# A change to a kernel

A Trainium2 kernel in raw Bass. Each change is traced through the code before it is run; then its result is given, and at the end why.

## The inputs

From the reference program:

~~~python
D_MODEL = 1024
BATCH = 1
SEQ = 256
DEPTH = 2
N_A_LAYERS = DEPTH // 2
N_B_LAYERS = DEPTH - N_A_LAYERS
N_DENSE = (DEPTH + 1) // 2
N_MOE = DEPTH // 2
RMS_EPS = 1e-6
A_HEADS = 4
A_INNER = D_MODEL
A_HEAD_DIM = A_INNER // A_HEADS
A_CONV = 4
A_CHUNK = 64
B_HEADS = 16
B_HEAD_DIM = D_MODEL // B_HEADS
B_KV_GROUPS = 4
B_REP = B_HEADS // B_KV_GROUPS
CMP_LEN = 32
CMP_STRIDE = 16
CMP_HIDDEN = 256
SEL_BLOCK = 64
SEL_TOPN = 16
WINDOW = 512
NSA_Q_BLOCK = 32
FORCED_SCORE = 1e4
FFN_DENSE = 2816
N_EXPERTS = 8
TOP_K = 2
FFN_EXPERT = 3584
FFN_TOKEN_BLOCK = 128
kernel_name = "yoco_mlstm_nsa_moe_block"
_drawn_inputs = setup_inputs
def setup_inputs(seed: int = 0) -> dict:
    key = jax.random.key(seed)
    ks = jax.random.split(key, 24)
    f32 = jnp.float32
    def nrm(k, shape, s):
        return jax.random.normal(k, shape, f32) * s
    D = D_MODEL
    HD = B_HEADS * B_HEAD_DIM
    GD = B_KV_GROUPS * B_HEAD_DIM
    i_bias = nrm(ks[4], (N_A_LAYERS, A_HEADS), 0.1)
    f_bias = jnp.linspace(3.0, 6.0, A_HEADS, dtype=f32)[None, :] + nrm(ks[5], (N_A_LAYERS, A_HEADS), 0.1)
    return {
        "x": nrm(ks[0], (BATCH, SEQ, D), 1.0),
        "norm_mix": 1.0 + nrm(ks[1], (DEPTH, D), 0.02),
        "norm_ffn": 1.0 + nrm(ks[2], (DEPTH, D), 0.02),
        "a_w_in": nrm(ks[3], (N_A_LAYERS, D, 4 * A_INNER + 2 * A_HEADS), D ** -0.5),
        "a_b_gate": jnp.concatenate([i_bias, f_bias], axis=-1),
        "a_conv": nrm(ks[6], (N_A_LAYERS, A_CONV, 2 * A_INNER), A_CONV ** -0.5),
        "a_norm_h": 1.0 + nrm(ks[7], (N_A_LAYERS, A_INNER), 0.02),
        "a_w_out": nrm(ks[8], (N_A_LAYERS, A_INNER, D), A_INNER ** -0.5),
        "norm_kv": 1.0 + nrm(ks[9], (D,), 0.02),
        "b_w_kv": nrm(ks[10], (D, 6 * GD), D ** -0.5),
        "b_cmp_pos": nrm(ks[11], (CMP_LEN, 2, B_HEAD_DIM), 0.02),
        "b_cmp_w1": nrm(ks[12], (2, CMP_LEN * B_HEAD_DIM, CMP_HIDDEN), (CMP_LEN * B_HEAD_DIM) ** -0.5),
        "b_cmp_w2": nrm(ks[13], (2, CMP_HIDDEN, B_HEAD_DIM), CMP_HIDDEN ** -0.5),
        "b_w_q": nrm(ks[14], (N_B_LAYERS, D, HD + 3 * B_HEADS), D ** -0.5),
        "b_b_gate": nrm(ks[15], (N_B_LAYERS, 3 * B_HEADS), 0.02),
        "b_w_out": nrm(ks[16], (N_B_LAYERS, HD, D), HD ** -0.5),
        "f_w_gu": nrm(ks[17], (N_DENSE, D, 2 * FFN_DENSE), D ** -0.5),
        "f_w_down": nrm(ks[18], (N_DENSE, FFN_DENSE, D), FFN_DENSE ** -0.5),
        "m_router": nrm(ks[19], (N_MOE, D, N_EXPERTS), D ** -0.5),
        "m_w_gu": nrm(ks[20], (N_MOE, N_EXPERTS, D, 2 * FFN_EXPERT), D ** -0.5),
        "m_w_down": nrm(ks[21], (N_MOE, N_EXPERTS, FFN_EXPERT, D), FFN_EXPERT ** -0.5),
        "norm_final": 1.0 + nrm(ks[22], (D,), 0.02),
    }
def setup_inputs(seed=0):
    import zlib
    import numpy as np
    out = dict(_drawn_inputs(seed))
    spreads = {}
    factors = {'norm_kv': 2.724, 'b_cmp_pos': 3.321, 'b_b_gate': 5.025, 'norm_final': 2.824}
    for name, (base, spread) in spreads.items():
        noise = np.random.default_rng([zlib.crc32(name.encode()), seed]).standard_normal(out[name].shape)
        drawn = base * np.exp(spread * noise) if base else spread * noise
        out[name] = __import__('jax').numpy.asarray(drawn.astype(out[name].dtype))
    for name, factor in factors.items():
        out[name] = (out[name] * factor).astype(out[name].dtype)
    return out
~~~

## The kernel

This version passes the check below. Parts that the changes do not touch are left out, as marked.

~~~python
import concourse.bass as bass
from concourse import mybir
from contextlib import ExitStack
P = 128
D, T = 1024, 256
NT, KD = T // P, D // P
HA, DA = 4, 256
HB, DB, G, R = 16, 64, 4, 4
NC_, CL, CS = 15, 32, 16
CH = 256
FD, NE, FE = 2816, 8, 3584
EPS = 1e-6
# ... lines 13 to 17 left out
UP_SLOTS, DOWN_SLOTS = 28, 14
JOB_SLOTS = UP_SLOTS + DOWN_SLOTS
PAIRS, PAIRS_MAX = NE // 2, NE // 2 + 4
CAP_B = 64
# ... lines 22 to 24 left out
AHEAD = 3
SC = 4
TURN = 4
# ... lines 28 to 36 left out
def trunk(nc, x, packed, wts, moe, norm_ffn1, norm_final, out):
# ... lines 38 to 60 left out
    sg, sg_at = sb("sg", [P, NT, 512])
    av, _ = sb("av", [P, NT, 512])
# ... lines 63 to 65 left out
    ident, _ = sb("ident", [P, P])
# ... lines 67 to 132 left out
    sgt, _ = sb("sgt", [P, 2, 4 * CAP_B], F32, pk_at)
    avt, _ = sb("avt", [P, 2, 4 * CAP_B], F32, pk_at + 8 * CAP_B * 4)
    fold, _ = sb("fold", [P, CAP_B], F32, tri_at)
    assert edge[0] <= nc.sbuf_usable_end, edge[0]
    B = [ctx.enter_context(nc.psum_tensor(f"bank{i}", [P, 512], F32)) for i in range(8)]
    def sem(name):
        return ctx.enter_context(nc.semaphore(name))
# ... lines 140 to 150 left out
    s_y, s_xu = sem("y_ready"), sem("x_updated")
# ... lines 152 to 175 left out
    s_lg, s_le, s_lex = sem("logits"), sem("logits_shifted"), sem("logits_exp")
    s_selm, s_rank, s_tab = sem("chosen"), sem("ranked"), sem("jobs_ready")
    s_sel, s_gs, s_sgc = sem("one_hot"), sem("places"), sem("places_copied")
    s_ga, s_gr, s_gt = sem("gathered"), sem("gathered_copied"), sem("gathered_transposed")
# ... lines 180 to 186 stand in the diff
    Q_SLOT = (57, 58, 63, 64)
    def job_slot(e, s):
        return moe[e, s, :, :].rearrange("e p n -> p (e n)")
    def weights(buf, n, b):
# ... lines 191 to 203 left out
            engine.wait_ge(s_used, n + 1)
    def up_slot(c, h, u, paired):
        return (3 if paired else 2) * (2 * c + h) + u
    def column(job):
        return slice(job, job + 1) if isinstance(job, int) else bass.ds(job, 1)
    def down_slot(d, paired):
        return 3 * d + 2 if paired else d
    block = ctx.enter_context(nc.Block())
    @block.sync
    def _(sp):
        def load(n, src, base=0, off=0):
            if base or n >= RAW:
                sp.wait_ge(s_used, off + n - RAW + 1)
            sp.dma_start(raw[:, n % RAW, :], src).then_inc(landed[n % RAW], 16)
# ... lines 218 to 226 left out
        def phase_loads(i, first, up, down):
            n = first
            for d in range(DOWN_SLOTS):
                if up is not None:
                    for u in range(2):
                        load(n, job_slot(bass.ds(up, 1), 2 * d + u), 1, i * (2 * JOB_SLOTS))
# ... lines 233 to 255 left out
    def _(pool):
# ... lines 257 to 262 left out
        step(g.memset(ident[:], 0.0))
        step(g.affine_select(out=ident[:], in_=ident[:], compare_op=ALU.not_equal, fill=1.0, base=0,
# ... lines 265 to 312 left out
        pool.wait_ge(s_xu, 8)
# ... lines 314 to 334 left out
    def _(act):
        a = nc.scalar.activation
        done = [0]
        def split_to(m):
            while done[0] <= min(m, N0 - 1 + TURN):
# ... lines 340 to 343 left out
                a(w_hi[:, n % SPLIT, :], raw[:, n % RAW, :], ACT.Copy).then_inc(s_hi, 1)
                done[0] += 1
        def split_half(n, second):
# ... lines 347 to 350 left out
            a(w_hi[:, n % SPLIT, w], raw[:, n % RAW, w], ACT.Copy).then_inc(s_hi if second else s_hh, 1)
            if second:
                done[0] += 1
        def square(i, t, updates=None, dst=xn):
            if updates is not None:
                act.wait_ge(s_xu, updates + 2 * (t + 1))
            else:
                act.wait_ge(s_x[t], 16)
            a(dst[:, t, :], xs[:, t, :], ACT.Square, accum_out=stats[:, 4 * i + t:4 * i + t + 1]).then_inc(s_sq, 1)
# ... lines 360 to 369 left out
        def ht_high(p, gain, base, dst=ht_hi, banks=(0, 1, 2, 3)):
# ... lines 371 to 379 left out
        a(ws_hi[:, :, 0:WS], pk[:, C_WS:C_END].rearrange("p (k n) -> p k n", k=KD), ACT.Copy).then_inc(s_wshi, 1)
# ... lines 381 to 387 left out
        def em_rows():
# ... lines 389 to 391 left out
            a(small[:, 16:32], B[5][:, 0:16], ACT.Copy).then_inc(s_colc, 1)
# ... lines 393 to 409 left out
        for c in range(2):
            split_to(V0 + 2 * c + 1 + AHEAD)
            for t in range(NT):
                tile_ready(act, s_v, c, t, V0 + 2 * c + 1)
                a(va[:, t, 2 * c:2 * c + 2, 0:DA], B[2 + t - 2 * c][:, :].rearrange("p (h d) -> p h d", h=2),
                  ACT.Copy).then_inc(s_vc, 1)
# ... lines 416 to 449 left out
        def act_high(bank, dst, n):
            act.wait_ge(s_tp, n)
            a(dst, bank, ACT.Copy).then_inc(s_tph, 1)
# ... lines 453 to 455 left out
        for c in range(6):
# ... lines 457 to 459 left out
            for t in range(NT):
# ... lines 461 to 464 left out
                a(sg[:, t, 0:width], B[t][:, 0:width], ACT.Silu, scale=stats[:, 6 + t:7 + t]).then_inc(s_silu, 1)
# ... lines 466 to 473 left out
        for i in range(4):
            split_to(KV0 + i + AHEAD)
            act.wait_ge(s_used, KV0 + i + 1)
            bank = B[4 + i % 2]
            lower = bank[0:64, :].rearrange("p (b t) -> p b t", b=2)
            if i < 2:
                a(ct[0:64, i, 0::2, :], lower, ACT.Copy).then_inc(s_kva, 1)
                a(ct[64:128, i, 0::2, 0:T - 1], lower[:, :, 1:T], ACT.Copy).then_inc(s_kva, 1)
            else:
                a(kt[0:64, i - 2, 0::2, :], lower, ACT.Copy).then_inc(s_kva, 1)
                a(kt[64:128, i - 2, 0::2, :], lower, ACT.Copy).then_inc(s_kva, 1)
            if i == 2:
                act.wait_ge(s_xf, 2)
                act.wait_ge(s_const, 3)
                a(xc_hi[:], xf[:], ACT.Copy).then_inc(s_xch, 1)
# ... lines 489 to 495 left out
        for c in range(2):
            split_to(W10 + 2 * c + 1 + AHEAD)
            act.wait_ge(s_used, W10 + 2 * c + 2)
            a(hid[:, c, :], B[6 + c][0:G * NC_, 0:CH], ACT.Silu).then_inc(s_hid, 1)
        act.wait_ge(s_sf, 1)
        a(sc[0:WS, 2, 0:T], B[2][0:WS, 0:T], ACT.Copy).then_inc(s_sfc, 1)
        q_copied(2)
        act.wait_ge(s_hidt, 1)
        a(hidt[:].rearrange("p c h n -> p (c h n)"), B[4][:, 0:4 * G * NC_], ACT.Copy).then_inc(s_hidc, 1)
# ... lines 505 to 508 left out
        a(kc[:, 0:G * NC_], B[5][:, 0:G * NC_], ACT.Copy).then_inc(s_kc, 1)
        for r in range(R):
            a(vbd[32 * r:32 * r + NC_, :, r * DB:(r + 1) * DB],
              B[6][0:NC_, 0:G * DB].rearrange("p (g d) -> p g d", g=G), ACT.Copy).then_inc(s_kc, 1)
        split_to(BO0 + 1)
        def v_copied(i):
            act.wait_ge(s_used, VV0 + i + 1)
            a(vv[:, :, i, :], B[4 + i][:, :].rearrange("p (t d) -> p t d", t=2), ACT.Copy).then_inc(s_kva, 2)
# ... lines 517 to 519 left out
        def cmp_t(t):
            act.wait_ge(s_ct, t + 1)
            a(pct[:, cmp_tile(t), :], B[7][:, :], ACT.Copy).then_inc(s_ctc, 1)
# ... lines 523 to 528 left out
        def head_t(n):
# ... lines 530 to 534 left out
            a(ptg[grp % 2][:, 0:blocks, n % R, :], B[(3, 6)[n % 2]][:, 0:blocks * P].rearrange("p (b q) -> p b q", b=blocks),
              ACT.Copy).then_inc(s_atc, 1)
        def group_high(grp):
            t, g = ORDER[grp]
            act.wait_ge(s_av, grp + 1)
            for odd in range(2):
                a(ht_hi[64 * odd:64 * odd + 64, 2 * g:2 * g + 2, t * P:(t + 1) * P],
                  B[4 + grp % 2][0:64, :].rearrange("p (k o q) -> p o k q", k=2, o=2)[:, odd, :, :],
                  ACT.Copy).then_inc(s_aoh, 1)
        head_exp(0)
        for n in range(2 * HB):
            first = sc[:, n % SC, 0:P * (head(n)[0] + 1)]
            act.wait_ge(s_cf, n + 1)
            a(first, first, ACT.Copy, scale=coef[:, 0, n:n + 1]).then_inc(s_sca, 1)
# ... lines 549 to 568 left out
        def gained_high(t):
            act.wait_ge(s_hgx, t + 1)
            a(hg_hi[:, t, :], xn[:, t, :], ACT.Copy).then_inc(s_hgh, 1)
# ... lines 572 to 574 left out
        act.wait_ge(s_xu, 11)
        a(xn[:, 1, 0:512], xs[:, 1, 0:512], ACT.Square, accum_out=stats[:, 20:21]).then_inc(s_sqh, 1)
        act.wait_ge(s_xu, 12)
# ... lines 578 to 583 left out
        split_to(N0 - 1 + TURN)
        def gathered_rows(h, bank, n):
            act.wait_ge(s_ga, n + h + 1)
            a(rows_g[:, h * 512:(h + 1) * 512], bank[:, :], ACT.Copy).then_inc(s_gr, 1)
        def gathered_high(h, bank, n, kind):
            first, width = (0, P) if kind == 0 else (4, CAP_B)
            act.wait_ge(s_gt, n + h + 1)
            a(ht_hi[:, first + 2 * h:first + 2 * h + 2, :].rearrange("p k (o t) -> p (k o) t", o=2)[:, :, 0:width],
              bank[:, :].rearrange("p (k t) -> p k t", k=4)[:, :, 0:width], ACT.Copy).then_inc(s_gah, 1)
        def places_copied(job, k):
            act.wait_ge(s_gs, job + 1)
            a(gcol[:, k:k + 1], B[6][:, 2 * P:2 * P + 1], ACT.Copy).then_inc(s_gc, 1)
            a(selt[:, k, :], B[6][:, 0:2 * P], ACT.Copy).then_inc(s_sgc, 1)
# ... lines 597 to 601 left out
        def phase(i, first, up, up_plus, down, gather, gather_job):
            paired = up is not None and down is not None
            length = (UP_SLOTS if up is not None else 0) + (DOWN_SLOTS if down is not None else 0)
            nxt = [TURN]
            def split(m):
                while nxt[0] <= m and (up is not None or nxt[0] < length):
                    n = first + nxt[0]
                    act.wait_ge(landed[n % RAW], i * (16 * 2 * JOB_SLOTS // RAW) + 16 * (n // RAW + 1))
                    act.wait_ge(s_used, i * (2 * JOB_SLOTS) + (n - SPLIT + 1))
                    a(w_hi[:, n % SPLIT, :], raw[:, n % RAW, :], ACT.Copy).then_inc(s_hi, 1)
                    nxt[0] += 1
            def used(m):
                act.wait_ge(s_used, i * (2 * JOB_SLOTS) + (first + m + 1))
# ... lines 615 to 623 stand in the diff
                  avt[:, c % 2, :].rearrange("p (k t) -> p k t", k=4), ACT.Copy).then_inc(s_bhi, 1)
            for m in range(DOWN_SLOTS):
                c, h = divmod(m, 2)
                if up is None:
                    split(down_slot(m, paired) + AHEAD)
# ... lines 629 to 631 left out
                last = up_slot(c, h, 1, paired)
                if up == 0 and h == 0:
                    split(last + AHEAD)
                    used(last)
                    act.wait_ge(s_mul, (i + up_plus) * 7 + (12 + c))
                    a(sg[:, 0, :], B[0][:, :], ACT.Silu).then_inc(s_silu, 1)
                    if c:
                        high_a(c - 1, up_plus)
                elif up == 0:
                    split(last + AHEAD)
                    if c == 0 and down == 1:
# ... lines 643 to 648 stand in the diff
                    if c >= 2:
                        act.wait_ge(s_bt, i * 7 + (c - 1))
                    a(sg[:, c % 2, :], B[0][:, :], ACT.Copy).then_inc(s_bg, 1)
                    if c:
# ... lines 653 to 655 left out
                else:
                    split(last + AHEAD)
                    used(last)
                    a(av[:, c % 2, :], B[1][:, :], ACT.Copy).then_inc(s_bu, 1)
                    if gather is not None and m == gather + 4:
# ... lines 661 to 667 stand in the diff
                    if m == gather + 3 or (m == gather + 4 and up == 0):
                        gathered_rows(m - gather - 3, B[7], gather_job * 2)
                    if m in (gather + 5, gather + 7):
                        gathered_high((m - gather - 5) // 2, B[7], gather_job * 2, 1 - up)
            split(length - 1 + AHEAD)
            if down is not None:
                act.wait_ge(s_gc, i * 2 + (down + 1))
                for h in range(2):
                    if h == 0:
                        act.wait_ge(s_y, i * 2 + (9 + down + 1))
                    else:
# ... lines 679 to 686 stand in the diff
        def both_phases(i):
            phase(i, N0 + UP_SLOTS, 1, 0, 0, 3, i * 2 + 2)
            phase(i, N0 + UP_SLOTS + JOB_SLOTS, 0, 1, 1, 3, i * 2 + 3)
        for i in range(PAIRS - 2):
# ... lines 691 to 697 left out
    def _(dve):
        v = nc.vector
        done, ch = [0], [0]
        def split_to(m):
            while done[0] <= min(m, N0 - 1 + TURN):
# ... lines 703 to 718 left out
        def normed_tile(i, t):
            dve.wait_ge(s_rstd, NT * i + t + 1)
            v.tensor_scalar(xn[:, t, :], xs[:, t, :], stats[:, 4 * i + 2 + t:4 * i + 3 + t], None,
                            ALU.mult).then_inc(s_xn, 1)
# ... lines 723 to 725 left out
        def tile_low(p, t, gain, banks, pairs=range(4)):
            for b in pairs:
                dve.wait_ge(s_hth, 8 * p + 4 * t + b + 1)
                for k in (2 * b, 2 * b + 1):
                    dst = ht_lo[:, k, t * P:(t + 1) * P]
                    ins = v.scalar_tensor_tensor(dst, B[banks[b]][:, (k % 2) * P:(k % 2 + 1) * P],
                                                 pk[:, C_GAIN + 8 * gain + k:C_GAIN + 8 * gain + k + 1],
                                                 ht_hi[:, k, t * P:(t + 1) * P].bitcast(F32), ALU.mult, ALU.subtract)
                ins.then_inc(s_htl, 1)
        def ht_low(p, gain, hi=ht_hi, lo=ht_lo, banks=(0, 1, 2, 3)):
            for b in range(4):
                dve.wait_ge(s_hth, 8 * p + 2 * b + 2)
                for k in (2 * b, 2 * b + 1):
                    v.scalar_tensor_tensor(lo[:, k, :], B[banks[b]][:, (k % 2) * 256:(k % 2) * 256 + 256],
                                           pk[:, C_GAIN + 8 * gain + k:C_GAIN + 8 * gain + k + 1],
                                           hi[:, k, :].bitcast(F32), ALU.mult, ALU.subtract).then_inc(s_htl, 1)
        def residual(stage, banks, last_slot, parts=range(4)):
            for n in parts:
# ... lines 744 to 750 left out
                v.tensor_tensor(xv, xv, B[b][:, :], ALU.add).then_inc(s_xu, 1)
# ... lines 752 to 758 left out
        def gate_rows():
# ... lines 760 to 762 left out
            v.scalar_tensor_tensor(rows[:, 2, :], rows[:, 1, :], -1.0, rows[:, 1, :], ALU.mult, ALU.max).then_inc(s_lnx, 1)
            dve.wait_ge(s_lnx, 1)
            step(v.tensor_scalar(rows[:, 1, :], rows[:, 1, :], 0.0, None, ALU.min))
        def gate_scans():
# ... lines 767 to 772 left out
            v.tensor_tensor(rows[:, 6, :], rows[:, 3, :], rows[:, 5, :], ALU.add).then_inc(s_rows, 1)
# ... lines 774 to 793 left out
        for h in range(HA):
            dve.wait_ge(s_nm, 1)
            src = B[6 + h // 2][:, (h % 2) * T:(h % 2) * T + T]
            v.tensor_tensor(wd[:, h, 0:T], src, tri_mask[:, :], ALU.add).then_inc(s_arg, 1)
            v.tensor_tensor(wd[:, h, T:384], src[:, P:T], tri_mask[:, 0:P], ALU.add).then_inc(s_arg, 1)
        split_to(O0 + AHEAD - 1)
        def weighted(h):
# ... lines 801 to 804 left out
            v.scalar_tensor_tensor(pd[:, h % 2, :], B[4 + h % 2][:, 0:384], DA ** -0.5, wd[:, h, :],
                                   ALU.mult, ALU.mult).then_inc(s_p, 1)
# ... lines 807 to 848 left out
        def dense_low(c):
            for b in range(2 if c < 5 else 1):
                dve.wait_ge(s_tph, 2 * c + b + 1)
                dst = slice((4 * c + 2 * b) * T, (4 * c + 2 * b + 2) * T)
                v.tensor_tensor(at_lo[:, dst], B[4 + b][:, :], at_hi[:, dst].bitcast(F32), ALU.subtract).then_inc(s_tpl, 1)
        for c in range(6):
# ... lines 855 to 860 left out
            for t in range(NT):
# ... lines 862 to 865 left out
                v.scalar_tensor_tensor(av[:, t, 0:width], B[2 + t][:, 0:width], stats[:, 6 + t:7 + t], sg[:, t, 0:width],
                                       ALU.mult, ALU.mult).then_inc(s_mul, 1)
# ... lines 868 to 873 left out
        def token_blocks():
            for c in range(2):
                dve.wait_ge(s_kva, 2 * c + 2)
                dve.wait_ge(s_kvd, 2 * c + 2)
                dst = xf[:, 960 * c:960 * c + 960].rearrange("p (j n) -> p j n", j=16)
                for g in range(G):
                    src = ct[:, c, g, :]
# ... lines 881 to 905 left out
        for n, col in enumerate((8, 36)):
            v.tensor_tensor(gat[:, :, 24 * n:24 * n + 24],
                            B[2][:, T:T + 2 * WS].rearrange("p (t n) -> p t n", t=2)[:, :, col:col + 24],
                            pk[:, C_BG + 24 * n:C_BG + 24 * n + 24].rearrange("p (o n) -> p o n", o=1)
                            .broadcast_to([P, 2, 24]), ALU.add).then_inc(s_ngb, 1)
# ... lines 911 to 930 left out
        def cmp_probs(t):
# ... lines 932 to 936 left out
            v.tensor_tensor(p, p, cmx[:, 1, :].rearrange("p (h o) -> p h o", o=1).broadcast_to([P, HB, NC_]),
                            ALU.mult).then_inc(s_cp, 1)
        def head_bias(n):
# ... lines 940 to 944 left out
            dst = sc[:, n % SC, 0:2 * lk].rearrange("p (b k) -> p b k", b=2)
# ... lines 946 to 949 left out
            v.tensor_reduce(att[:, 0, :, n:n + 1], dst, AX.X, ALU.max, negate=True).then_inc(s_ab, 1)
        def head_scale(n):
# ... lines 952 to 955 left out
            v.tensor_tensor(coef[:, :, n:n + 1], coef[:, :, n:n + 1],
                            gat[:, t, 3 * h + 1:3 * h + 3].rearrange("p (b o) -> p b o", o=1), ALU.mult).then_inc(s_cf, 1)
            dve.wait_ge(s_cf, n + 1)
            last = sc[:, n % SC, lk:2 * lk]
            v.tensor_scalar(last, last, coef[:, 1, n:n + 1], None, ALU.mult).then_inc(s_scd, 1)
        def group_low(grp):
            t, g = ORDER[grp]
            dve.wait_ge(s_aoh, 2 * grp + 2)
            for odd in range(2):
                dst = (slice(64 * odd, 64 * odd + 64), slice(2 * g, 2 * g + 2), slice(t * P, (t + 1) * P))
                v.tensor_tensor(ht_lo[dst], B[4 + grp % 2][0:64, :].rearrange("p (k o q) -> p o k q", k=2, o=2)[:, odd, :, :],
                                ht_hi[dst].bitcast(F32), ALU.subtract).then_inc(s_aol, 1)
# ... lines 968 to 991 left out
        def gained(t):
            dve.wait_ge(s_rstd, NT * 3 + t + 1)
            dve.wait_ge(s_g1b, 16)
            v.scalar_tensor_tensor(xn[:, t, :], xs[:, t, :], stats[:, 14 + t:15 + t], g1b[:], ALU.mult, ALU.mult).then_inc(s_hgx, 1)
# ... lines 996 to 1059 left out
        def job_tables(part):
# ... lines 1061 to 1077 left out
            elif part == 3:
                v.tensor_scalar(large, order, 4.5, None, ALU.is_gt).then_inc(s_dc, 1)
                v.tensor_scalar(number, order, 2.0, -1.0, ALU.mult, ALU.add).then_inc(s_dc, 1)
# ... lines 1081 to 1083 left out
            elif part == 4:
                v.tensor_tensor(number, number, order, ALU.add).then_inc(s_dc, 1)
# ... lines 1086 to 1088 left out
            elif part == 5:
                step(v.tensor_tensor(over, cnt, cap, ALU.is_gt))
                step(v.tensor_tensor_scan(rank, ones[:, 0:NE], over, 0.0, ALU.mult, ALU.add))
            elif part == 6:
# ... lines 1093 to 1095 left out
                step(v.tensor_tensor(picks[:, NE:12, :], picks[:, NE:12, :], each(over, 4), ALU.mult))
            elif part == 7:
                row = rt[:, 14:16, :].rearrange("p a b -> p (a b)")
                names = pwork.rearrange("p t k e -> p (t k) e")[0:1, 0:12, :]
                step(v.tensor_tensor(names, picks[0:1, :, :],
                                     iot[0:1, :].rearrange("p (o e) -> p o e", o=1).broadcast_to([1, 12, NE]), ALU.mult))
                v.tensor_scalar(row[0:1, 0:1], rank[0:1, NE - 1:NE], float(PAIRS - 1), None, ALU.add).then_inc(s_dc, 1)
                v.tensor_reduce(row[0:1, 1:1 + NE], names[:, 0:NE, :], AX.X, ALU.add).then_inc(s_dc, 1)
                ch[0] += 2
                step(v.tensor_reduce(row[0:1, 1 + NE:1 + NE + 8:2], names[:, NE:12, :], AX.X, ALU.add))
                v.tensor_copy(tab[0:1, 0:32], row[0:1, 0:32]).then_inc(s_tab, 1)
            elif part == 8:
                spread(posj, r[6], 1, NE - 1, early)
                v.tensor_scalar(posj[:, :, early], posj[:, :, early], -1.0, None, ALU.add).then_inc(s_dc, 1)
# ... lines 1110 to 1116 left out
            else:
                spread(posj, r[6], NE, 4, late)
                step(v.tensor_scalar(posj[:, :, late], posj[:, :, late], -1.0, None, ALU.add))
        def gathered_low(h, bank, n, kind):
            dve.wait_ge(s_gah, n + h + 1)
            if kind == 0:
                v.tensor_tensor(ht_lo[:, 2 * h:2 * h + 2, :].rearrange("p k t -> p (k t)"), bank[:, :],
                                ht_hi[:, 2 * h:2 * h + 2, :].rearrange("p k t -> p (k t)").bitcast(F32),
                                ALU.subtract).then_inc(s_gal, 1)
            else:
                both = ht_hi[:, 4 + 2 * h:6 + 2 * h, :].rearrange("p k (o t) -> p (k o) t", o=2)
                v.tensor_tensor(both[:, :, CAP_B:P], bank[:, :].rearrange("p (k t) -> p k t", k=4)[:, :, CAP_B:P],
                                both[:, :, 0:CAP_B].bitcast(F32), ALU.subtract).then_inc(s_gal, 1)
# ... lines 1130 to 1133 left out
        split_to(N0 - 1 + TURN)
        def phase(i, first, up, up_plus, down, gather, gather_job):
            paired = up is not None and down is not None
            length = (UP_SLOTS if up is not None else 0) + (DOWN_SLOTS if down is not None else 0)
            nxt = [TURN]
            def split(m):
                while nxt[0] <= m and (up is not None or nxt[0] < length):
                    n = first + nxt[0]
                    dve.wait_ge(s_hi, i * (2 * JOB_SLOTS) + (n + 1))
                    v.tensor_tensor(w_lo[:, n % RAW, :], raw[:, n % RAW, :], w_hi[:, n % SPLIT, :].bitcast(F32),
                                    ALU.subtract).then_inc(s_lo, 1)
                    nxt[0] += 1
            def low_a(c, plus):
                dve.wait_ge(s_tph, (i + plus) * 7 + (11 + c + 1))
                dst = slice(4 * c * P, (4 * c + 4) * P)
                v.tensor_tensor(at_lo[:, dst], B[4 + c % 2][:, :], at_hi[:, dst].bitcast(F32), ALU.subtract).then_inc(s_tpl, 1)
            def product_a(c):
                dve.wait_ge(s_used, i * (2 * JOB_SLOTS) + (first + up_slot(c, 1, 1, paired) + 1))
# ... lines 1152 to 1164 stand in the diff
                both = at_b[:, 4 * c * P:(4 * c + 4) * P].rearrange("p (k t) -> p k t", k=4)
                v.tensor_tensor(both[:, :, CAP_B:P], avt[:, c % 2, :].rearrange("p (k t) -> p k t", k=4),
                                both[:, :, 0:CAP_B].bitcast(F32), ALU.subtract).then_inc(s_blo, 1)
            def updates(job, rows):
                for n in rows:
                    t, half = divmod(n, 2)
                    dve.wait_ge(s_scat, job * 4 + (n + 1))
                    dve.wait_ge(s_xu, job * 4 + (9 + n))
                    xv = xs[:, t, half * 512:(half + 1) * 512]
                    v.tensor_tensor(xv, xv, B[6 + half][:, :], ALU.add).then_inc(s_xu, 1)
            for m in range(DOWN_SLOTS):
                c, h = divmod(m, 2)
                if up is None:
                    split(down_slot(m, paired) + AHEAD)
# ... lines 1179 to 1181 left out
                last = up_slot(c, h, 1, paired)
                if up == 0 and h == 0:
                    split(last + AHEAD)
                    if c:
                        low_a(c - 1, up_plus)
                elif up == 0:
                    split(last + AHEAD)
                    if c == 0 and down == 1:
                        low_b(6, 0)
                    product_a(c)
# ... lines 1192 to 1199 stand in the diff
                    split(last + 1)
                    if c:
                        low_b(c - 1, 0)
                    split(last + AHEAD)
# ... lines 1204 to 1206 left out
                if gather is not None:
                    if m == gather:
                        if down is not None:
                            dve.wait_ge(s_gs, i * 2 + (down + 2))
                        one_hot(column(gather_job), P if up else CAP_B)
                    if m in (gather + 5, gather + 7):
                        gathered_low((m - gather - 5) // 2, B[7], gather_job * 2, 1 - up)
            split(length - 1 + AHEAD)
            if down is not None:
                dve.wait_ge(s_gc, i * 2 + (down + 1))
                for h in range(2):
                    dve.wait_ge(s_yh, i * 4 + (2 * down + h + 1))
# ... lines 1219 to 1224 stand in the diff
                    t, half = divmod(n, 2)
                    dve.wait_ge(s_scat, i * 8 + (4 * down + n + 1))
                    dve.wait_ge(s_xu, i * 8 + (4 * down + 9 + n))
                    xv = xs[:, t, half * 512:(half + 1) * 512]
                    v.tensor_tensor(xv, xv, B[bank][:, :], ALU.add).then_inc(s_xu, 1)
                    split(length - 1 + min(AHEAD + n, TURN))
            split(length - 1 + TURN)
        phase(0, N0, 0, 0, None, 3, 1)
# ... lines 1233 to 1244 left out
        for t in range(NT):
            dve.wait_ge(s_rstd, 4 * NT + t + 1)
            v.scalar_tensor_tensor(xn[:, t, :], xs[:, t, :], stats[:, 18 + t:19 + t], gfb[:], ALU.mult,
                                   ALU.mult).then_inc(s_fin, 1)
    @block.tensor
    def _(pe):
        mm = nc.tensor.matmul
        def mm3(out_, sh, sl, mh, ml, first, last):
            mm(out_, sh, mh, start=first, stop=False)
            mm(out_, sh, ml, start=False, stop=False)
            return mm(out_, sl, mh, start=False, stop=last)
        def wait_slot(n, i=None):
            pe.wait_ge(s_lo, (n if i is None else i * JOB_SLOTS + n) + 1)
        def transposed(p, xn_count, banks=(0, 1, 2, 3)):
            for t in range(NT):
                pe.wait_ge(s_xn, xn_count - NT + t + 1)
                for k in range(KD):
                    ins = nc.tensor.transpose(B[banks[k // 2]][:, (k % 2) * 256 + t * P:(k % 2) * 256 + (t + 1) * P],
                                              xn[:, t, k * P:(k + 1) * P], ident[:])
                    if t == NT - 1 and k % 2:
                        ins.then_inc(s_xt, 1)
        def turned_tile(t, xn_count, banks):
            pe.wait_ge(s_xn, xn_count)
            for k in range(KD):
                ins = nc.tensor.transpose(B[banks[k // 2]][:, (k % 2) * P:(k % 2 + 1) * P], xn[:, t, k * P:(k + 1) * P], ident[:])
                if k % 2:
                    ins.then_inc(s_xt, 1)
        def turned_x(t, stage, halves, banks):
            for h in halves:
                pe.wait_ge(s_xu, 4 * stage + 2 * t + h + 1)
                for k in range(4 * h, 4 * h + 4):
                    ins = nc.tensor.transpose(B[banks[k // 2]][:, (k % 2) * P:(k % 2 + 1) * P], xs[:, t, k * P:(k + 1) * P],
                                              ident[:])
# ... lines 1278 to 1288 left out
        def features(n, bank, fresh=None, hi=ht_hi, lo=ht_lo):
# ... lines 1290 to 1298 left out
        def wide(n, b, banks, kt0, nkt, first, last, sem_, hi=hth, lo=htl, fresh=None):
# ... lines 1300 to 1309 left out
        def down(n, banks, kt0, first, last, hi=hth, lo=htl, fresh=None):
# ... lines 1311 to 1322 left out
        def down_two(n, banks, kt0, first, last, turns, fresh=None):
# ... lines 1324 to 1342 left out
        def small_features(bank, fresh=None):
# ... lines 1344 to 1376 left out
        def scores(h):
# ... lines 1378 to 1382 left out
            bank = B[4 + h % 2]
# ... lines 1384 to 1388 left out
        def numerator(h):
# ... lines 1390 to 1399 left out
            mm(n1[:, 0:DA + 1], p[:, T:384], va[:, 1, h, :], start=False, stop=True).then_inc(s_num, 1)
# ... lines 1401 to 1561 left out
        def group_part(grp, j):
# ... lines 1563 to 1569 left out
            bank = B[4 + grp % 2]
# ... lines 1571 to 1628 left out
        mm(B[1][:, 2 * NE:4 * NE], ones[:], rt[:, 5, :], start=True, stop=True).then_inc(s_rank, 1)
# ... lines 1630 to 1636 left out
        def places(job):
            for t in range(NT):
                mm(B[6][:, 2 * P:2 * P + 1], sel_oh[:, t, :].bitcast(F32), gatej[:, t, column(job)], start=t == 0, stop=t == 1)
            for t in range(NT):
                ins = nc.tensor.transpose(B[6][:, t * P:(t + 1) * P], sel_oh[:, t, :].bitcast(F32), ident[:])
            ins.then_inc(s_gs, 1)
        def gather_t(h, bank, job):
            pe.wait_ge(s_gr, job * 2 + (h + 1))
            for k in range(4):
                ins = nc.tensor.transpose(bank[:, k * P:(k + 1) * P], rows_g[:, (4 * h + k) * P:(4 * h + k + 1) * P], ident[:])
            ins.then_inc(s_gt, 1)
        def gu(i, n, s, bank, kind):
            pe.wait_ge(s_lo, i * (2 * JOB_SLOTS) + (n + 1))
            half = s % 2
            for k in range(4):
                kk = 4 * half + k
                block = slice((kk % 2) * P, (kk % 2) * P + P)
                if kind == 0:
                    ins = mm3(bank[:, :], ht_hi[:, kk // 2, block], ht_lo[:, kk // 2, block], weights(w_hi, n, 512)[:, k, :],
                              weights(w_lo, n, 512)[:, k, :], kk == 0, kk == 7)
                else:
                    both = ht_hi[:, 4 + kk // 2, block]
                    mm(bank[:, :], both, weights(w_hi, n, 512)[:, k, :], start=kk == 0, stop=False)
                    ins = mm(bank[:, :], both, weights(w_lo, n, 512)[:, k, :], start=False, stop=kk == 7)
            ins.then_inc(s_used, 1)
        def down_part(i, n, d, kind):
# ... lines 1663 to 1665 left out
            else:
                pe.wait_ge(s_blo, i * 7 + (d // 2 + 1))
            for half in range(2):
                for k in range(2):
                    kk = 2 * d + k
                    block, w = slice(kk * P, (kk + 1) * P), slice(half * 512, half * 512 + 512)
                    first, last = d == 0 and k == 0, d == 13 and k == 1
                    if kind == 0:
                        ins = mm3(B[2 + half][:, :], at_hi[:, block], at_lo[:, block], weights(w_hi, n, 1024)[:, k, w],
                                  weights(w_lo, n, 1024)[:, k, w], first, last)
                    else:
                        mm(B[2 + half][:, :], at_b[:, block], weights(w_hi, n, 1024)[:, k, w], start=first, stop=False)
                        ins = mm(B[2 + half][:, :], at_b[:, block], weights(w_lo, n, 1024)[:, k, w], start=False, stop=last)
# ... lines 1679 to 1693 left out
        def phase(i, first, up, up_plus, down, gather_at, gather_job, following):
            paired = up is not None and down is not None
            length = (UP_SLOTS if up is not None else 0) + (DOWN_SLOTS if down is not None else 0)
            def turned(c, plus):
                pe.wait_ge(s_mul, (i + plus) * 7 + (12 + c + 1))
                if c >= 2:
                    pe.wait_ge(s_tpl, (i + plus) * 7 + (11 + c - 1))
                elif down == 1:
                    pe.wait_ge(s_bact, i * 7 + 7)
# ... lines 1703 to 1720 stand in the diff
                if up is not None:
                    if m == 1 and down is not None:
                        pe.wait_ge(s_xu, i * 8 + (4 * down + 11))
                    if m == 2 and down is not None:
                        pe.wait_ge(s_xu, i * 8 + (4 * down + 12))
                    if c and up == 0:
                        pe.wait_ge(s_mul if h else s_silu, (i + up_plus) * 7 + (12 + c))
                    elif c:
                        pe.wait_ge(s_bu if h else s_bg, i * 7 + c)
                    for u in range(2):
                        if m:
                            gu(i, first + up_slot(c, h, u, paired), 2 * m + u, B[h], up)
                    if h == 0 and c and up == 0:
                        turned(c - 1, up_plus)
                    if m == 0 and up == 1:
                        turned(6, 0)
# ... lines 1737 to 1743 stand in the diff
                    if m == gather_at + 2:
                        gather(0, B[7], gather_job)
                    if m == gather_at + 3:
                        pe.wait_ge(s_gr, gather_job * 2 + 1)
# ... lines 1748 to 1754 left out
            if following is not None:
                pe.wait_ge(s_gal, gather_job * 2 + 2)
                if up == 0:
# ... lines 1758 to 1760 left out
                for u in range(2):
                    gu(i, first + length + u, u, B[0], following)
            if down is None:
                return
            if up == 0:
                pe.wait_ge(s_mul, (i + up_plus) * 7 + (12 + 7))
                pe.wait_ge(s_tpl, (i + up_plus) * 7 + (11 + 6))
            else:
                pe.wait_ge(s_bact, i * 7 + 6)
            if up is None:
                pe.wait_ge(s_xu, i * 8 + 16)
            if paired:
                pe.wait_ge(s_sgc, i * 2 + (down + 2))
            for n, b in enumerate((6, 7, 1, 5)):
                t, half = divmod(n, 2)
                pe.wait_ge(s_yl, i * 4 + (2 * down + half + 1))
                sel = selt[:, down, t * P:(t + 1) * P]
                mm(B[b][:, :], sel, y_hi[:, half * 512:(half + 1) * 512], start=True, stop=False)
                mm(B[b][:, :], sel, y_lo[:, half * 512:(half + 1) * 512], start=False, stop=True).then_inc(s_scat, 1)
        phase(0, N0, 0, 0, None, 3, 1, 1)
        pe.wait_ge(s_tab, 1)
        rounds = pe.value_load(tab[0:1, 0:1], min_val=PAIRS - 1, max_val=PAIRS_MAX - 1)
# ... lines 1783 to 1792 left out
def kernel(**inputs):
# ... lines 1794 to 1802 left out
    for n, g in enumerate(gains):
# ... lines 1804 to 1856 left out
~~~

## The check

Each version is built for the chip and then run in the instruction-level simulator with its race detector on. The run must end, and the outputs must be finite and agree with the reference within bounds. A version can fail by a data race, a semaphore race, a deadlock, NaN or inf, wrong values, a read of memory that it has not written, or a refusal by the build. The simulator fills memory that was never written with NaN and refuses most reads of bytes that still belong to an earlier tile. The race detector takes semaphore waits and drains, with what follows from them, as order. Queue order serves between TensorE's matmuls and transposes, except in the row-tile case below; on another engine it does not order a compute instruction's write after an earlier compute instruction's read, whatever the distance. It also counts as data races, when nothing orders them, two engines on one PSUM bank and 32-partition quadrant, reads included; two matmuls from different row tiles of one tiling mode into one bank and quadrant; and two Pool instructions in which different Q7 cores both read or both write the same 16 partitions, the cores being counted from each operand's start partition. A wait on an engine's compute instruction covers its earlier compute instructions. Most reads of SBUF or PSUM bytes last written under another tensor's name are refused, padding included.

## Change 1, to the kernel above

~~~diff
--- before.py
+++ after.py
@@ -180,7 +180,7 @@
     s_gah, s_gal = sem("gathered_hi"), sem("gathered_lo")
     s_gc, s_gates = sem("place_gates_copied"), sem("token_gates_ready")
     s_bg, s_bu, s_bt = sem("b_gate_copied"), sem("b_up_copied"), sem("b_folded")
-    s_bsilu, s_bact, s_bhi, s_blo = sem("b_silu_done"), sem("b_act_done"), sem("b_at_hi_ready"), sem("b_at_lo_ready")
+    s_bcopy, s_bsum, s_bsilu, s_bact, s_bhi, s_blo = sem("b_high_copied"), sem("b_summed"), sem("b_silu_done"), sem("b_act_done"), sem("b_at_hi_ready"), sem("b_at_lo_ready")
     s_yh, s_yl, s_scat, s_fin = sem("y_hi_ready"), sem("y_lo_ready"), sem("scattered"), sem("final_ready")
     QK0, V0, O0, WO0 = 0, 8, 12, 16
     FF0, DN0, KV0, W10, VV0, BO0, N0 = 20, 42, 53, 59, 65, 67, 71
@@ -615,9 +615,17 @@
             def high_a(c, plus):
                 act.wait_ge(s_tp, (i + plus) * 7 + (11 + c + 1))
                 a(at_hi[:, 4 * c * P:(4 * c + 4) * P], B[4 + c % 2][:, :], ACT.Copy).then_inc(s_tph, 1)
+            def high_parts(c):
+                act.wait_ge(s_bt, i * 7 + (c + 1))
+                if c >= 2:
+                    act.wait_ge(s_bact, i * 7 + (c - 1))
+                    act.wait_ge(s_blo, i * 7 + (c - 1))
+                for bank, dst in ((B[4], sgt), (B[5], avt)):
+                    a(dst[:, c % 2, :].rearrange("p (k t) -> p k t", k=4),
+                      bank[:, :].rearrange("p (k o t) -> p k o t", k=4, o=2)[:, :, 0, :], ACT.Copy).then_inc(s_bcopy, 1)
             def silu_b(c, plus):
-                act.wait_ge(s_bt, (i + plus) * 7 + (c + 1))
-                a(sgt[:, c % 2, :], B[4 + c % 2][:, 0:4 * CAP_B], ACT.Silu).then_inc(s_bsilu, 1)
+                act.wait_ge(s_bsum, (i + plus) * 14 + (2 * c + 1))
+                a(sgt[:, c % 2, :], sgt[:, c % 2, :], ACT.Silu).then_inc(s_bsilu, 1)
             def high_b(c, plus):
                 act.wait_ge(s_bact, (i + plus) * 7 + (c + 1))
                 a(at_b[:, 4 * c * P:(4 * c + 4) * P].rearrange("p (k t) -> p k t", k=4)[:, :, 0:CAP_B],
@@ -643,6 +651,8 @@
                         high_b(6, 0)
                 elif h == 0:
                     split(last + AHEAD)
+                    if c:
+                        silu_b(c - 1, 0)
                     used(last)
                     if c == 0:
                         act.wait_ge(s_mul, i * 7 + (12 + 7))
@@ -661,7 +671,7 @@
                         gathered_rows(1, B[7], gather_job * 2)
                     if c < 6:
                         split(last + AHEAD + 2)
-                        silu_b(c, 0)
+                        high_parts(c)
                 if m == 3 and down is not None:
                     places_copied(i * 2 + (down + 1), up)
                 if gather is not None:
@@ -679,8 +689,10 @@
                         used(length - 1)
                     a(y_hi[:, h * 512:(h + 1) * 512], B[2 + h][:, :], ACT.Copy, scale=gcol[:, down:down + 1]).then_inc(s_yh, 1)
             if up == 1:
+                high_parts(6)
+            split(length - 1 + TURN)
+            if up == 1:
                 silu_b(6, 0)
-            split(length - 1 + TURN)
         phase(0, N0, 0, 0, None, 3, 1)
         act.wait_ge(s_tab, 1)
         rounds = act.value_load(tab[0:1, 0:1], min_val=PAIRS - 1, max_val=PAIRS_MAX - 1)
@@ -1152,13 +1164,16 @@
                 dve.wait_ge(s_silu, (i + up_plus) * 7 + (12 + c + 1))
                 dve.wait_ge(s_tp, (i + up_plus) * 7 + (11 + c))
                 v.tensor_tensor(av[:, 0, :], sg[:, 0, :], B[1][:, :], ALU.mult).then_inc(s_mul, 1)
+            def sums_b(c, plus):
+                for n, (bank, dst) in enumerate(((B[4], sgt), (B[5], avt))):
+                    dve.wait_ge(s_bcopy, (i + plus) * 14 + (2 * c + n + 1))
+                    sums = dst[:, c % 2, :].rearrange("p (k t) -> p k t", k=4)
+                    v.tensor_tensor(sums, sums, bank[:, :].rearrange("p (k o t) -> p k o t", k=4, o=2)[:, :, 1, :],
+                                    ALU.add).then_inc(s_bsum, 1)
             def product_b(c, plus):
                 dve.wait_ge(s_bsilu, (i + plus) * 7 + (c + 1))
-                if c >= 2:
-                    dve.wait_ge(s_bhi, (i + plus) * 7 + (c - 1))
-                    dve.wait_ge(s_blo, (i + plus) * 7 + (c - 1))
-                v.tensor_tensor(avt[:, c % 2, :], sgt[:, c % 2, :], B[4 + c % 2][:, 4 * CAP_B:8 * CAP_B],
-                                ALU.mult).then_inc(s_bact, 1)
+                dve.wait_ge(s_bsum, (i + plus) * 14 + (2 * c + 2))
+                v.tensor_tensor(avt[:, c % 2, :], sgt[:, c % 2, :], avt[:, c % 2, :], ALU.mult).then_inc(s_bact, 1)
             def low_b(c, plus):
                 dve.wait_ge(s_bact, (i + plus) * 7 + (c + 1))
                 dve.wait_ge(s_bhi, (i + plus) * 7 + (c + 1))
@@ -1192,8 +1207,10 @@
                 elif h == 0:
                     if c:
                         split(last + 2)
+                        sums_b(c - 1, 0)
+                    split(last + AHEAD)
+                    if c:
                         product_b(c - 1, 0)
-                    split(last + AHEAD)
                     if c == 0:
                         low_a(6, 0)
                 else:
@@ -1219,6 +1236,8 @@
                     v.scalar_tensor_tensor(y_lo[:, h * 512:(h + 1) * 512], B[2 + h][:, :], gcol[:, down:down + 1],
                                            y_hi[:, h * 512:(h + 1) * 512].bitcast(F32), ALU.mult, ALU.subtract).then_inc(s_yl, 1)
                 if up == 1:
+                    sums_b(6, 0)
+                    split(length - 1 + TURN)
                     product_b(6, 0)
                     split(length - 1 + TURN)
                 for n, bank in enumerate((6, 7, 1, 5)):
@@ -1703,18 +1722,16 @@
                 for j in range(4):
                     ins = nc.tensor.transpose(B[4 + c % 2][:, j * P:(j + 1) * P], av[:, 0, j * P:(j + 1) * P], ident[:])
                 ins.then_inc(s_tp, 1)
-            def folded(c):
+            def turned_b(c):
                 pe.wait_ge(s_bg, i * 7 + (c + 1))
                 pe.wait_ge(s_bu, i * 7 + (c + 1))
-                if c >= 2:
-                    pe.wait_ge(s_bact, i * 7 + (c - 1))
+                if c:
+                    pe.wait_ge(s_bsum, i * 14 + 2 * c)
                 else:
                     pe.wait_ge(s_tpl, i * 7 + (11 + 7))
                 for half, src in enumerate((sg, av)):
                     for j in range(4):
-                        to = (4 * half + j) * CAP_B
-                        ins = mm(B[4 + c % 2][:, to:to + CAP_B], src[:, c % 2, j * P:(j + 1) * P], fold[:],
-                                 start=True, stop=True)
+                        ins = nc.tensor.transpose(B[4 + half][:, j * P:(j + 1) * P], src[:, c % 2, j * P:(j + 1) * P], ident[:])
                 ins.then_inc(s_bt, 1)
             for m in range(DOWN_SLOTS):
                 c, h = divmod(m, 2)
@@ -1737,7 +1754,7 @@
                 if down is not None:
                     down_part(i, first + down_slot(m, paired), m, down)
                 if h == 1 and up == 1:
-                    folded(c)
+                    turned_b(c)
                 if m == 2 and paired:
                     places(i * 2 + (down + 1))
                 if gather_at is not None:
~~~

### Trace

1. Hunks in order.
- Semaphores: `s_bcopy` and `s_bsum` are added.
- ACT `high_parts(c)` is new: it reads the first 64 columns of each 128 in `B[4]` and `B[5]` and writes `sgt`/`avt` slot c%2, two increments of `s_bcopy`. `silu_b` is now in place on `sgt` after `s_bsum`.
- ACT up==1, h==0: `silu_b(c - 1, 0)` before `used(last)`. At h==1, `high_parts(c)` replaces `silu_b(c, 0)` for c<6.
- ACT tail: `high_parts(6)`, the split to TURN, then `silu_b(6, 0)`.
- DVE `sums_b(c)` is new: it adds the other 64 columns of `B[4]`, `B[5]` into `sgt`, `avt`, two increments of `s_bsum`. `product_b` now reads only SBUF, and its waits on `s_bhi` and `s_blo` go.
- DVE loop: `sums_b(c-1)`, split, `product_b(c-1)`. Tail: `sums_b(6)`, split, `product_b(6)`.
- PE: `folded` becomes `turned_b`, eight transposes, `sg` into `B[4]` and `av` into `B[5]` for every c. Its wait is `s_bsum` for c>0.
- PE call site renamed.

2. Shapes and legality. A transpose of `src[:, c % 2, j * P:(j + 1) * P]` is 128 by 128, and four fill 512 columns, one 2 KiB bank. The view `p (k o t)` with k=4, o=2 leaves t=64=CAP_B. The destination, 4*64=256 columns, matches `sgt[P, 2, 256]`. Column 64+t holds the low part of token t, so copy plus add equals the old fold product. The DVE add takes one PSUM input and one SBUF input, and the skill page on PSUM allows one PSUM tensor input. All PSUM reads are fp32. This closes.

3. Counts. Each pair i gives seven c values, hence 14 `s_bcopy` and 14 `s_bsum`. For c=0, `silu_b(0)` waits `14i + 1`, met by the first sum, and `product_b(0)` waits `14i + 2`. For c=3 the figures are 14i+7 and 14i+8. For c=6 they are 14i+13 and 14i+14. `turned_b(c)` waits `i * 14 + 2 * c`, which is both sums of c-1. Each semaphore has one incrementing engine, so no different set of increments can meet a wait.

4. Does the steady loop hang? Take c=3. PE at m=7 waits `s_bsum` 14i+6, given by `sums_b(2)`, which DVE issues at m=6 after `split(last + 2)`. ACT issued `high_parts(2)` at m=5 and, at m=6, `split(last + AHEAD)` before `silu_b(2)`; DVE's splits up to AHEAD therefore have their `s_hi`. DVE reaches `product_b(2)` after the same split, with `silu_b(2)` needing only `s_bsum`. At m=7 `high_parts(3)` waits `s_bt` 4, `s_bact` 2 and `s_blo` 2; product 1 was issued by DVE at m=4, and `low_b(1)` at m=5. No cycle appears. At c=0, `turned_b(0)` waits `s_tpl` 7i+18, from `low_a(6, 0)` in DVE's m=0 step.

5. Could an SBUF slot be overwritten early? `high_parts(2)` writes slot 0 of `sgt` and `avt`. Readers of c=0 are `sums_b(0)`, `silu_b(0)` and `product_b(0)`, covered by `s_bact` 7i+1; `high_b(0)` on ACT; and `low_b(0)` on DVE, which waits `s_bhi` 7i+1 and gives `s_blo` 7i+1. The wait `act.wait_ge(s_blo, i * 7 + (c - 1))` thus covers ACT's own read too, which is where the two waits dropped from `product_b` went. For c=0 of the next pair, `s_bt` follows DVE's `low_a(6, 0)`, which DVE issues after `low_b(6, 0)` of the preceding phase. The slots close. The in-place Silu reads after `s_bsum`, which follows the copy.

6. Banks 4 and 5 inside the loop. ACT reads `B[4]`, then `B[5]`. DVE reads `B[4]` after bcopy 2c+1 and `B[5]` after 2c+2, so ACT and DVE never meet in one bank. PE rewrites both only after `s_bsum` 2c, which follows both ACT copies. At c=0 both banks are taken: `B[4]` was last read by `low_a(6)` and is covered by `s_tpl` 18; `B[5]` was last read by `low_a(5)` or by the scatter addition of n=3 in the preceding phase, both earlier DVE instructions than `low_a(6)`, so the same wait covers them. This closes.

7. Who else writes `B[5]` at the end of the up==1 phase? That phase is `phase(i, N0 + UP_SLOTS, 1, 0, 0, 3, i * 2 + 2)`, with down=0. PE ends it with `for n, b in enumerate((6, 7, 1, 5))`, so the n=3 scatter writes `B[5]`. Before the change c=6 used `B[4 + 6 % 2]`, bank 4, and `B[5]` was last used by c=5. Now `turned_b(6)` at m=13 puts the `av` transposes of c=6 into `B[5]`, still to be read.
   The waits PE makes after that, in the branch for up==1, are `pe.wait_ge(s_bact, i * 7 + 6)`, then `s_sgc` i*2+2, then `s_yl` i*4+1 and i*4+2. `s_bact` 7i+6 is `product_b(5)`, issued by DVE at m=12, before `turned_b(6)` output is even read. `s_sgc` comes from `places_copied` at ACT's m=3 step.

8. Does `s_yl` give the missing order? DVE's tail runs both `y_lo` instructions with `.then_inc(s_yl, 1)` and only afterwards `sums_b(6, 0)`. A wait on `s_yl` covers earlier DVE work, not the later sums. ACT's tail writes both `y_hi` halves with `s_yh` and then issues `high_parts(6)`; `s_yl` follows `s_yh`, again before `high_parts(6)`. The `following` part waits on `s_gal` and on used slots, which belong to the gather at m=8 and m=10, earlier than the tail. Its few left-out lines stand after `if up == 0`, and likely do not order this pair. The printed lines between it and the n=3 matmuls contain no wait on `s_bcopy` 14i+14 or `s_bsum` 14i+14.
   So the n=3 matmul with `start=True` into `B[5]` is unordered against ACT's copy from `B[5]` and DVE's add from `B[5]`. Both are accesses of one bank and all four quadrants by two engines. If PE came early, the up half of chunk 6 would also be replaced by scatter results.

9. Do the DVE additions repair it? They follow `sums_b(6)` on DVE and wait for `s_scat`; they order PE before DVE's additions, not the sums before PE. Banks 6, 7 and 1 are not read by the new code. `B[4]` is not written by the scatter, and is next written by `turned` in the following phase.

10. The tail for deadlock: DVE's `sums_b(6)` needs `high_parts(6)`, which needs `s_bt` 7i+7, `s_bact` 7i+5 and `s_blo` 7i+5, all from before. ACT's split then feeds DVE's split, and `silu_b(6)` precedes `product_b(6)`. Nothing waits for the scatter. No hang is seen.

11. Weighing. The counts, slots, shapes and loop order hold. The fault is the reuse of `B[5]` by the scatter of the up==1, down=0 phase, guarded only by `s_bact` 7i+6, a guard that matched the old bank alternation. The absence of order is present in every such phase on every schedule, the first pair included. Wrong values from it would depend on timing, so the race is the first fault forecast.

Verdict before the run: it fails with a data race (chance of passing: 4 in 100).

### Result

The version failed with a data race.

~~~text
PsumBankConflict: PSUM bank conflict (core 0): PE WRITE(bank5) and the earlier Activation READ(bank5) both use PSUM bank 5, partitions 0-31, and nothing orders them: the earlier instruction is Activation instruction #551 and engine PE is only synchronized with Activation instructions through #549.
Prior Instruction I-4056 : ACT Activation out=[dt.float32@avt_125_set:[[512, 128], [1, 256]]] in=[dt.float32@bank5_set:[[512, 128], [128, 4], [1, 64]], 0, 1, 0] func=ActivationFunctionType.Copy  update:S[b_high_copied]++1
Current Instruction I-12910 :  PE Matmult wait:S[y_lo_ready]>=2 out=[dt.float32@bank5_set:[[512, 128], [1, 512]]] in=[dt.float32r@y_hi_99_set+512:[[1024, 128], [1, 512]], dt.float32r@selt_109_set+128:[[512, 128], [1, 128]]] start_tensor_calc=True stop_tensor_calc=False tile_size=(128, 128) tile_position=(0, 0) 
~~~

## Trying a fix

Steps 7 and 8 found this fault: the message's PE write of `bank5`, waiting `y_lo_ready` >= 2, is the n=3 scatter of pair 0, and Activation #551 is the `avt` copy in `high_parts(6)`, ordered only through #549. The scatter needs both sums of chunk 6.

~~~diff
--- before.py
+++ after.py
@@ -1792,4 +1792,6 @@
                 t, half = divmod(n, 2)
                 pe.wait_ge(s_yl, i * 4 + (2 * down + half + 1))
+                if up == 1 and n == 3:
+                    pe.wait_ge(s_bsum, i * 14 + 14)
                 sel = selt[:, down, t * P:(t + 1) * P]
                 mm(B[b][:, :], sel, y_hi[:, half * 512:(half + 1) * 512], start=True, stop=False)
~~~

Count 14i+14 comes from the second sum of `sums_b(6)`, which reads `B[5]` after ACT's copy of it, so both readers precede the scatter. That sum needs `s_bt` 7i+7, given at m=13, and stands ahead of the tail's splits and of every `s_scat` wait, so no cycle should arise. Scatters 6, 7 and 1 stay free. The remaining risk is a hidden fault in a left-out line or at a pair boundary, which seems small. Chance of passing: 88 in 100.

The patched version passed the check.

The pass confirms, in the simulator only (the patched version was not run on a chip), that the wait orders the scatter after both readers. It cures the fault at its one printed place and gives up only the overlap of that scatter, and of the PE instructions queued behind it, with the copies and the sums of chunk 6. The n=3 scatter overwrites only `B[5]`, so it needs only the second of the two sums; count 14i+14 brings the first with it. The forecast puts those sums "ahead of the tail's splits"; `split(length - 1 + AHEAD)` comes before them, but it does not wait for the scatter.

## Why change 1 failed

The rule is stated by the check and by the Trainium skill's page on PSUM: two engines in one bank and quadrant need an order, and the chip does not arbitrate. The kernel before change 1 was protected because chunk 6 used `B[4 + c % 2]`, bank 4, and `product_b(5)` had finished with bank 5. A chip could raise `PSUM_COLLISION` or lose the up half (not run).

The trace in hindsight. Steps 7 and 8 decided it and reached the reported pair. Step 8 says that the `following` part waits on "used slots, which belong to the gather"; `gu` waits on `s_lo` and only increments `s_used`. The conclusion holds: the slots `length` and `length + 1` are covered by DVE's `split(length - 1 + AHEAD)`, with `AHEAD = 3`, which comes before `sums_b(6, 0)`. Step 10's "Nothing waits for the scatter" is true only of the instructions that it lists: DVE's additions wait for `s_scat`, but they stand after `product_b(6, 0)`, so they close no cycle.

Step 2's equality with the fold product rests on left-out lines that fill `fold`, and step 8 presumes that the unseen lines after `if up == 0` do not order the pair. The first result settles that nothing there orders the pair. The patched version's pass supports the slot, count and deadlock closures of steps 3 to 6 and 10, in the simulator only.

To carry over. When chunks stop alternating between two PSUM banks and each fills both, recheck every later reuse of either bank: a wait on the second-last chunk that once freed a bank no longer covers the last chunk's readers.
